# A change to a kernel

A Trainium2 kernel in raw Bass. Each change is traced through the code before it is run; then its result is given, and at the end why.

## The inputs

From the reference program:

~~~python
D_MODEL = 1024
BATCH = 1
SEQ = 512
DEPTH = 2
N_A = max(1, DEPTH // 2)
N_B = DEPTH - N_A
HGRN_HEADS = 8
HGRN_DK = D_MODEL // HGRN_HEADS
HGRN_DV = D_MODEL // HGRN_HEADS
HGRN_FDIM = HGRN_HEADS * HGRN_DK
HGRN_CHUNK = 16
SB_HEADS = 8
SB_HEAD_DIM = 128
SB_DIM = SB_HEADS * SB_HEAD_DIM
SB_QBLOCK = 128
PEER_HEADS = 4
PEER_NKEYS = 128
PEER_N = PEER_NKEYS * PEER_NKEYS
PEER_DK = 256
PEER_TOPK = 16
PEER_TOKEN_BLOCK = 128
NORM_EPS = 1e-6
DEPTH_2 = 1
CONV_CH = 512
CONV_WIDTH = 31
N_HEADS = 8
N_KV_HEADS = 2
HEAD_DIM = 64
WINDOW = 128
ATTN_BLOCK = 128
N_GROUPS = 4
EXPERTS_PER_GROUP = 8
N_EXPERTS = N_GROUPS * EXPERTS_PER_GROUP
EXPERT_TOP_K = 2
D_FF_EXPERT = 512
MOE_BLOCK = 128
Q_DIM = N_HEADS * HEAD_DIM
KV_DIM = N_KV_HEADS * HEAD_DIM
IN_COLS = 2 * CONV_CH + Q_DIM + 2 * KV_DIM + 2 * D_MODEL
_drawn_inputs = setup_inputs
def setup_inputs(seed=0):
    out = dict(first_inputs(seed))
    for name, value in second_inputs(seed + 1).items():
        if name != "x":
            out[name + "_2"] = value
    return out
def setup_inputs(seed=0):
    import zlib
    import numpy as np
    out = dict(_drawn_inputs(seed))
    spreads = {}
    factors = {'norm_mix_g': 3.157,
     'norm_ffn_g': 3.292,
     'hgrn_onorm_g': 2.845,
     'kv_ada_b': 3.149,
     'kv_norm_g': 3.787,
     'ln_conv_g_2': 2.969,
     'ln_conv_b_2': 3.198,
     'sinks_2': 3.951,
     'b_expert_2': 9.667,
     'b_group_2': 3.629}
    for name, (base, spread) in spreads.items():
        noise = np.random.default_rng([zlib.crc32(name.encode()), seed]).standard_normal(out[name].shape)
        drawn = base * np.exp(spread * noise) if base else spread * noise
        out[name] = __import__('jax').numpy.asarray(drawn.astype(out[name].dtype))
    for name, factor in factors.items():
        out[name] = (out[name] * factor).astype(out[name].dtype)
    return out
~~~

## The kernel

This version passes the check below. Parts that the changes do not touch are left out, as marked.

~~~python
import concourse.bass as bass
from concourse import mybir
from contextlib import ExitStack
F32 = mybir.dt.float32
I32 = mybir.dt.int32
U32 = mybir.dt.uint32
ALU = mybir.AluOpType
ACT = mybir.ActivationFunctionType
AXIS_X = mybir.AxisListType.X
P = 128
D = 1024
SEQ = 512
TT = SEQ // P
KD = D // P
# ... lines 15 to 24 left out
def build_program(nc, A, out):
    ctx = ExitStack()
    with ctx:
        sems = {}
        def sem(name):
            if name not in sems:
                sems[name] = ctx.enter_context(nc.semaphore(name))
            return sems[name]
# ... lines 33 to 44 left out
        def mem(name, off, *dims, parts=(0, P), dt=None):
            pat, step = [], 1
            for d in reversed(dims):
                if isinstance(d, tuple):
                    pat.append([d[0], d[1]])
                    step = d[0] * d[1]
                else:
                    pat.append([step, d])
                    step *= d
            ap = bass.AP(arena, parts[0] * WORDS + layout[name] + off, [[WORDS, parts[1]]] + pat[::-1])
            return ap if dt is None else ap.bitcast(dt)
        def bank(b, off=0, *dims, parts=(0, P)):
            pat, step = [], 1
            for d in reversed(dims or (512,)):
                if isinstance(d, tuple):
                    pat.append([d[0], d[1]])
                    step = d[0] * d[1]
                else:
                    pat.append([step, d])
                    step *= d
            return bass.AP(psum, parts[0] * 4096 + b * 512 + off, [[4096, parts[1]]] + pat[::-1])
        ident = mem("ident", 0, P)
        ones = mem("ones", 0, P)
# ... lines 68 to 71 left out
        COL_SS, COL_RMS, COL_RSTD = 56, 60, 64
# ... lines 73 to 84 left out
        for hf in range(2):
# ... lines 86 to 94 left out
        for hf in range(2):
# ... lines 96 to 101 left out
        for hf in range(2):
# ... lines 103 to 139 left out
        def slot_free(sp, i):
# ... lines 141 to 146 left out
            else:
                hf = i >= marks["hgrn_in1"]
                sp.wait_ge(sem("a_pe"), a_pe(hf, A_LAST_USE[hf][i - marks[f"hgrn_in{int(hf)}"]]))
# ... lines 150 to 153 left out
        def w_arrived(pe, i):
# ... lines 155 to 167 stand in the diff
                chained[who] += 1
                ins.then_inc(sem(f"chain_{who}"), 1)
                eng.wait_ge(sem(f"chain_{who}"), chained[who])
            return link
# ... lines 172 to 175 left out
        H = lambda t, n0=0, n=D: mem("h", t * D + n0, n)
        MOD0 = dict(g1=("moda", 0), sh2=("moda", 1), sc2=("moda", 3), g2=("moda", 5))
        MOD1 = dict(g1=("moda", 0), sh2=("moda", 1), sc2=("moda", 3), g2=("t", 2))
        MODC = lambda n, k=0, w=1: mem("tiny", dict(shkv=0, sckv=8, sh1=16, sc1=24, sh1_0=64, sc1_0=72)[n] + k, w)
# ... lines 180 to 190 left out
        def setup_pool(pool):
# ... lines 192 to 194 left out
                               pattern=[[-1, P]], channel_multiplier=1).then_inc(sem("ident"), 1)
# ... lines 196 to 205 left out
            pool.wait_ge(sem("ident"), 1)
# ... lines 207 to 219 left out
                link(pool.tensor_copy(mem("cols", 72, 32, parts=(32 * q, 32)), mem("ident", 32 * q, 32, parts=(32 * q, 32))))
# ... lines 221 to 238 left out
        def setup_act(act):
            for at, n, row in ((0, 16, A["kv_ada_b"]), (16, 16, A["ada_b"][1, 0:2 * D]),
                               (32, 8, A["kv_norm_g"]), (40, 8, A["norm_mix_g"][1]), (96, 8, A["hgrn_onorm_g"][0])):
                act.dma_start(STAGED(at, n), row.rearrange("(k p) -> k p", p=P)).then_inc(sem("staged"), 16)
            x_half(act, 0)
            act.dma_start(KEYS_RAW, KEYS0).then_inc(sem("keys_in"), 16)
            act.dma_start(mem("r1", 0, 2 * D, parts=(0, 1)), A["norm_ffn_g"].rearrange("(a l) n -> a (l n)", a=1))\
                .then_inc(sem("gains_in"), 16)
            act.wait_ge(sem("columns"), 1)
            act.activation(mem("tiny", 104, KD), mem("tiny", 48, KD), ACT.Silu).then_inc(sem("c_silu"), 1)
            act.wait_ge(sem("lb"), 1)
            act.activation(mem("cols", COL_LB, 8), mem("cols", COL_L0, 8), ACT.Sigmoid).then_inc(sem("lb"), 1)
            act.wait_ge(sem("consts"), 1)
        def setup_dve(dve):
            dve.wait_ge(sem("turned_columns"), 1)
            dve.tensor_copy(mem("tiny", 0, 104), bank(0, 0, 104)).then_inc(sem("columns"), 1)
            dve.wait_ge(sem("columns"), 1)
            dve.tensor_tensor(mem("cols", COL_L0, 8), mem("tiny", 56, 8), mem("tiny", 88, 8), ALU.subtract)\
               .then_inc(sem("lb"), 1)
            dve.wait_ge(sem("c_silu"), 1)
            dve.tensor_copy(mem("tiny", 128, KD, 32), mem("tiny", 104, (1, KD), (0, 32))).then_inc(sem("c_silu"), 1)
            dve.wait_ge(sem("lb"), 2)
            dve.tensor_scalar(mem("cols", COL_OMLB, 8), mem("cols", COL_LB, 8), -1.0, 1.0, ALU.mult, ALU.add)
            dve.wait_ge(sem("consts"), 1)
        def setup_pe(pe):
            pe.wait_ge(sem("ident"), 1)
            pe.wait_ge(sem("staged"), 160)
            pe.transpose(bank(0, 0, 104), STAGED(0, 104), mem("ident", 0, 104, parts=(0, 104))).then_inc(sem("turned_columns"), 1)
            pe.wait_ge(sem("c_silu"), 2)
            pe.wait_ge(sem("consts"), 1)
        def last_norm_act(act):
            for t in range(TT):
                act.wait_ge(sem("combined"), 2 * (t + 1))
                act.activation(mem("t", 2 * D, D), H(t), ACT.Square,
                               accum_out=mem("cols", COL_SS + t, 1)).then_inc(sem("norm_sq"), 1)
                act.wait_ge(sem("norm_sq"), t + 1)
                act.activation(mem("cols", COL_RMS + t, 1), mem("cols", COL_SS + t, 1), ACT.Sqrt, scale=1.0 / D,
                               bias=col(COL_EPS)).then_inc(sem("norm_rms"), 1)
# ... lines 277 to 372 left out
                link(dve.tensor_tensor(oh[0], small(o_sel, (1, NSEL), (0, PK)), mem("iota", 0, (0, NSEL), (1, PK)), ALU.is_equal))
# ... lines 374 to 425 left out
            dve.tensor_copy(bank(XB0, 0, D), mem("r0", t % TT * D, D)).then_inc(sem("x_copied"), 1)
# ... lines 427 to 472 left out
                              mem("cols", 72, (0, GR), (0, GR), (1, 32)), ALU.mult).then_inc(sem("spread"), 1)
# ... lines 474 to 494 left out
        four = lambda name: [f"{name}{i}" for i in range(4)]
# ... lines 496 to 558 left out
        def mod_acc_dve(dve, j, link):
# ... lines 560 to 567 left out
            for k in range(1, KD):
                ins = dve.scalar_tensor_tensor(MOD_ACC(j), MOD_W(j)[:, k, :], C_COL(k), MOD_ACC(j), ALU.mult, ALU.add)
# ... lines 570 to 594 left out
        def mod_out_dve(dve, j, link):
# ... lines 596 to 600 left out
            if j in ROW_NO:
                dve.wait_ge(sem(f"mod_bias{j % 4}"), 16 * sum(i <= j and i % 4 == j % 4 for i in ROW_NO))
                ins = dve.scalar_tensor_tensor(MOD_ROW(j), bank(4 + j % 2, 0, 512, parts=(0, 1)), float(is_scale), MOD_ROW(j),
# ... lines 604 to 820 left out
            def out(i, c, b):
                w_arrived(pe, marks["hgrn_out0"] + c)
                did(matmuls(pe, bank(b), lambda k: head("X", k, i * P, P), lambda k: wslot(marks["hgrn_out0"] + c)[:, k, :], KD))
# ... lines 824 to 1156 left out
            def added(i, c, b):
                on_pe(f"o{i + 2 * c}")
                link(dve.tensor_tensor(bank(b), bank(b), mod(MOD0["g1"], 512 * c, 512), ALU.mult))
                return dve.tensor_tensor(H(i, 512 * c, 512), H(i, 512 * c, 512), bank(b), ALU.add)
# ... lines 1161 to 1163 left out
                link(dve.scalar_tensor_tensor(XN(i), H(i), mem("cols", COL_RSTD + i, 1), mod(MOD0["sc2"]), ALU.mult, ALU.mult))
# ... lines 1165 to 1259 left out
                link(dve.scalar_tensor_tensor(XN(t), H(t), mem("cols", COL_RSTD + t, 1), mod(rows["sc2"]), ALU.mult, ALU.mult))
# ... lines 1261 to 1348 left out
        def block_act(act, hf):
# ... lines 1350 to 1370 left out
            for k in range(KD):
                if k % 2 == 0:
                    on_pe(f"turn{k // 2}")
                did(act.activation(XA(hf, k), bank(k // 2, (k % 2) * 256, 256), ACT.Identity,
                                   scale=MODC("sckv", k), bias=MODC("shkv", k)))
# ... lines 1376 to 1434 left out
        CW, CC = 31, 4
        PADW = CW - 1 + SEQ
# ... lines 1437 to 1442 left out
        C_SMALL = CC * PADW + 10 * P
        CCOL = lambda c, r, n=1: mem("r6", C_SMALL + c * CROWS + r, n)
# ... lines 1445 to 1450 stand in the diff
        X6 = lambda hf, k, o=0, n=256: mem("r1", hf * 2 * D + k * 256 + o, n)
# ... lines 1452 to 1456 left out
        GA = lambda m, o=0, n=256: mem("r5", 2 * D + m * 256 + o, n)
# ... lines 1458 to 1464 stand in the diff
# ... lines 1465 to 1472 left out
        C_PE = [(four("turn") + ["g0", "g1", "a0", "a1", "q0", "q1", "kk", "vv"] + heads
# ... lines 1474 to 1480 stand in the diff
                 for norms, heads, last in (
                     (["sq5_0", "rms5_0", "sq5_1", "rms5_1", "sq6_0", "rms6_0", "sq6_1", "rms6_1"], apart(ACT_HEADS),
# ... lines 1483 to 1495 stand in the diff
# ... lines 1496 to 1505 left out
        def second_pe(pe, hf):
            on_act = lambda name: pe.wait_ge(sem("c_act"), c_act(hf, name))
            on_dve = lambda name: pe.wait_ge(sem("c_dve"), c_dve(hf, name))
            did = lambda ins: ins.then_inc(sem("c_pe"), 1)
            def turned_both(src):
                for b in range(4):
                    for k in (2 * b, 2 * b + 1):
                        for i in range(2):
                            last = pe.transpose(bank(b, (k % 2) * 256 + i * P, P), src(2 * hf + i, k), ident)
                    did(last)
# ... lines 1516 to 1542 left out
                pe.wait_ge(sem("c_dve"), c_dve(0, "lg1"))
# ... lines 1544 to 1656 left out
            if hf:
                def out(i, c):
# ... lines 1659 to 1679 stand in the diff
# ... lines 1680 to 1682 left out
# ... lines 1683 to 1690 stand in the diff
                did(matmuls(pe, bank(i, 0, NL), lambda k: GA(k, i * P, P), ROUTER, KD))
            yield
        def second_act(act, hf):
            on_pe = lambda name: act.wait_ge(sem("c_pe"), c_pe(hf, name))
            on_dve = lambda name: act.wait_ge(sem("c_dve"), c_dve(hf, name))
            on_self = lambda name: act.wait_ge(sem("c_act"), c_act(hf, name))
            did = lambda ins: ins.then_inc(sem("c_act"), 1)
            def rms(i, name, junk="r1"):
                t = 2 * hf + i
                did(act.activation(mem(junk, t * D, D), H(t), ACT.Square, accum_out=mem("cols", COL_SS + t, 1)))
                on_self(f"sq{name}{i}")
                did(act.activation(mem("cols", COL_RMS + t, 1), mem("cols", COL_SS + t, 1), ACT.Sqrt, scale=1.0 / D,
                                   bias=col(COL_EPS)))
            if hf:
                act.wait_ge(sem("c_dve"), c_dve(0, "lg1"))
# ... lines 1706 to 1717 left out
                act.activation(mem("r6", C_SMALL, CC * CROWS), bank(0, 0, CC * CROWS), ACT.Copy).then_inc(sem("conv_cols"), 1)
# ... lines 1719 to 1790 left out
# ... lines 1791 to 1802 stand in the diff
                rms(i, "7_", "r0")
# ... lines 1804 to 1812 left out
        def second_dve(dve, hf, link):
            on_pe = lambda name: dve.wait_ge(sem("c_pe"), c_pe(hf, name))
            on_act = lambda name: dve.wait_ge(sem("c_act"), c_act(hf, name))
            on_self = lambda name: dve.wait_ge(sem("c_dve"), c_dve(hf, name))
            did = lambda ins: ins.then_inc(sem("c_dve"), 1)
            rstd = lambda t: link(dve.reciprocal(mem("cols", COL_RSTD + t, 1), mem("cols", COL_RMS + t, 1)))
            def taps(seg):
                done = sum(n for s, n in TAP_SEGS[hf].items() if s < seg)
                for q in range(done, done + TAP_SEGS[hf].get(seg, 0)):
# ... lines 1822 to 1825 left out
                    else:
                        dve.wait_ge(sem("tap"), hf * len(TAPS) + q - CC + 1)
                        ins = dve.scalar_tensor_tensor(Y2(hf, c), CV(c, 256 * hf + i, 256), CCOL(c, i), Y2(hf, c), ALU.mult, ALU.add)
# ... lines 1829 to 1834 stand in the diff
                dve.memset(V_2(0), 0.0)
                dve.drain().then_inc(sem("conv_pad"), 1)
# ... lines 1837 to 1841 left out
                did(dve.scalar_tensor_tensor(H(t), H(t), mem("cols", COL_RSTD + t, 1), FINAL_ROW, ALU.mult, ALU.mult))
# ... lines 1843 to 1846 left out
                did(dve.tensor_scalar(mem("r0", t * D, D), H(t), mem("cols", COL_RSTD + t, 1), None, ALU.mult))
# ... lines 1848 to 1865 left out
            for b in range(2):
                on_pe(f"a{b}")
                on_act(f"g{b}")
                did(dve.tensor_tensor(mem("r6", 2 * b * PADW + CW - 1 + 256 * hf, (PADW, 2), 256), bank(2 + b, 0, 2, 256),
                                      mem("r0", hf * 2 * D + 2 * b * 256, 2, 256), ALU.mult))
# ... lines 1871 to 1876 stand in the diff
# ... lines 1877 to 1930 left out
            for b in range(4):
# ... lines 1932 to 1934 left out
# ... lines 1935 to 1940 stand in the diff
                rstd(t)
                did(dve.scalar_tensor_tensor(mem("r0", t * D, D), H(t), mem("cols", COL_RSTD + t, 1), FFN_ROW, ALU.mult, ALU.mult))
            if hf:
# ... lines 1944 to 1954 stand in the diff
                    add = dve.tensor_tensor(H(g % 2, 512 * (g // 2), 512), H(g % 2, 512 * (g // 2), 512), bank(g), ALU.add)
# ... lines 1956 to 1961 left out
# ... lines 1962 to 1970 stand in the diff
            act.wait_ge(sem("b_act"), b_act(1, "sc3"))
            got = lambda ins: ins.then_inc(sem("c_const"), 16)
            got(act.dma_start(mem("moda", 3 * D, 512, parts=(0, CW)), A["w_dw_2"][0].rearrange("w a c -> w (a c)")))
            for i, name in enumerate(("b_dw_2", "ln_conv_g_2", "ln_conv_b_2")):
                got(act.dma_start(mem("moda", 3 * D, 512, parts=(CW + i, 1)), A[name][0:1]))
# ... lines 1976 to 1987 stand in the diff
# ... lines 1988 to 2007 left out
        def rows_pe(pe):
# ... lines 2009 to 2039 left out
        def rows_act(act):
# ... lines 2041 to 2043 left out
            for w in range(TILES // 2):
# ... lines 2045 to 2054 left out
                for s in range(STEPS):
# ... lines 2056 to 2063 left out
                    for _ in range(segs_at(w, s)):
# ... lines 2065 to 2072 stand in the diff
                mod_acc_dve(dve, j, link)
# ... lines 2074 to 2134 left out
        def rows_pool(pool):
# ... lines 2136 to 2155 left out
        TOPE, FF = 2, 512
        SLOTS, MOST = 32, SEQ // 32
# ... lines 2158 to 2162 left out
        def zero_slots(pool):
            link = linker(pool, "pool")
            pool.wait_ge(sem("acc_used"), TILES)
            link(pool.memset(ZEROS, 0.0))
# ... lines 2167 to 2252 stand in the diff
        def e_slot(e, m):
# ... lines 2254 to 2265 left out
        YB = lambda b, parts=(0, P): mem("moda", (640, 3 * D)[b], 256, parts=parts)
# ... lines 2267 to 2275 stand in the diff
            for q in qs:
                e, m = EXPERT_ORDER[q]
                if q == 0:
                    sp.wait_ge(sem("u_used"), U_ALL(TILES - 1))
                    sp.wait_ge(sem("v_used"), V_ALL(TILES - 1))
                if (e, m) == (1, 1):
                    sp.wait_ge(sem("c_act"), c_act(1, "silu"))
                    sp.wait_ge(sem("c_pe"), c_pe(1, "ga3"))
                if (e, m) == (1, 2):
                    sp.wait_ge(sem("c_act"), c_act(1, "silu"))
                if (e, m) == (2, 0):
# ... lines 2287 to 2293 stand in the diff
        def experts_pe(pe):
            def placed():
                for t in range(TT):
                    for q in range(4):
                        last = pe.matmul(bank(1, 0, 256, parts=quarter(q)), lhsT=PLACED(t), rhs=mem("r0", t * D + q * 256, 256),
# ... lines 2299 to 2305 stand in the diff
                for m in range(2):
# ... lines 2307 to 2315 left out
                    pe.wait_ge(sem("one_hot"), g + 2)
# ... lines 2317 to 2331 left out
            pe.sem_inc(sem("x_mm"), 1)
            pe.wait_ge(sem("y_out"), total + 1)
            pe.sem_inc(sem("y_mm"), 1)
        def block_pairs(eng):
            eng.wait_ge(sem("paired"), 1)
            return eng.value_load(m2(M_PAIRS, 1, dt=I32)[0:1], min_val=NE // 2, max_val=MAXB // 2)
        def experts_act(act):
            n = block_pairs(act)
            with act.Fori(0, n) as i:
# ... lines 2341 to 2347 stand in the diff
            def one_hot():
                dve.tensor_scalar(TO_SLOT(), TO_SLOT(), -float(SLOTS), None, ALU.add)
# ... lines 2350 to 2357 stand in the diff
            link(dve.tensor_scalar(m2(M_PAIRS, 1), m2(M_INC + NE - 1, 1), 1.0, None, ALU.add))
# ... lines 2359 to 2368 stand in the diff
                    dve.wait_ge(sem("gate_up_mm"), 2 * i + (b + 1))
# ... lines 2370 to 2372 left out
                    dve.transpose(HT(), HM((1, NF), (NF, SLOTS))).then_inc(sem("hT"), 1)
                    dve.wait_ge(sem("x_mm"), 2 * i + (b + 2))
                    transposed()
                    equal().then_inc(sem("equal"), 1)
                    dve.wait_ge(sem("equal"), 2 * i + (b + 1))
                    one_hot()
                    dve.wait_ge(sem("y_mm"), 2 * i + (b + 1))
                    dve.wait_ge(sem(f"y_stored{b}"), i * 64 + 16)
                    dve.tensor_copy(YB(b), bank(4, 0, 256)).then_inc(sem("y_out"), 1)
        def experts_pool(pool):
            for b in range(2):
                pool.dma_start(mem("moda", 1536 + 64 * b, 64, parts=(0, 1)),
                               A["g_final_2"].rearrange("(a n) -> a n", a=1)[:, 0:64]).then_inc(sem(f"y_stored{b}"), 16)
            for b in range(2):
                pool.wait_ge(sem(f"y_stored{b}"), 16)
            pool.wait_ge(sem("cleared"), 16 * N_CLEAR)
# ... lines 2389 to 2400 left out
        def combine_pool(pool):
            for i in range(TT * TOPE):
# ... lines 2403 to 2410 stand in the diff
                dve.scalar_tensor_tensor(H(t), H(t), mem("cols", COL_RSTD + t, 1), LAST_ROW, ALU.mult, ALU.mult)\
                   .then_inc(sem("norm_xn"), 1)
            dve.wait_ge(sem("g_in"), 16)
            for t in range(TT):
                dve.wait_ge(sem(f"y_back{t}"), 16 * TOPE)
# ... lines 2416 to 2420 left out
                                             ALU.mult, ALU.add).then_inc(sem("combined"), 1)
# ... lines 2422 to 2436 stand in the diff
            setup_sp(sp)
            load_weights(sp)
            expert_weights_sp(sp, range(3, 3 * NE))
            for t in range(TT):
                sp.wait_ge(sem("norm_xn"), t + 1)
                sp.dma_start(out[0, t * P:(t + 1) * P, :], H(t)).then_inc(sem("stored"), 16)
# ... lines 2443 to 2470 stand in the diff
    "peer_subkeys", "peer_u", "peer_v", "final_norm_g", "g_mix_2", "w_in_2", "w_dw_2", "b_dw_2",
# ... lines 2472 to 2489 left out
~~~

## The check

Each version is built for the chip and then run in the instruction-level simulator with its race detector on. The run must end, and the outputs must be finite and agree with the reference within bounds. A version can fail by a data race, a semaphore race, a deadlock, NaN or inf, wrong values, a read of memory that it has not written, or a refusal by the build. The simulator fills memory that was never written with NaN and refuses most reads of bytes that still belong to an earlier tile.

## Change 1, to the kernel above

~~~diff
--- before.py
+++ after.py
@@ -155,13 +155,6 @@
             same = [j for j in range(i % 2, i + 1, 2) if (j in BESIDE_GATHERS) == (i in BESIDE_GATHERS)]
             n = len(same) + sum(c in same for c in (marks["attn_out0"], marks["attn_out1"]))
             pe.wait_ge(w_ready(i), 16 * n)
-        ENG = ("pe", "act", "dve", "pool")
-        def enter(eng, n):
-            if n:
-                for e in ENG:
-                    eng.wait_ge(sem(f"left_{e}"), n)
-        def leave(eng, who):
-            eng.drain().then_inc(sem(f"left_{who}"), 1)
         chained = {"dve": 0, "act": 0, "pool": 0}
         def linker(eng, who):
             def link(ins):
@@ -1445,6 +1438,7 @@
         st2 = lambda off, h, n=2: mem("r6", C_SMALL + 136 + (h % 2) * 64 + off, n)
         SINKS = lambda h=0, n=1: mem("r6", C_SMALL + 264 + h, n)
         MIX2C = lambda k=0, n=1: mem("r6", C_SMALL + 272 + k, n)
+        FFN2C = lambda *dims: mem("r6", C_SMALL + 280, *dims)
         CONV_ROWS = mem("moda", 3 * D, 512, parts=(0, CROWS))
         SQ2 = lambda c: mem("moda", 3 * D + c * 256, 256)
         FINAL_ROW, FFN_ROW, LAST_ROW = (mem("moda", i * D, D) for i in range(3))
@@ -1458,7 +1452,7 @@
         HEAD = lambda h: (64 * (h // 4), 64)
         NGRP, EPG = 4, 8
         NE = NGRP * EPG
-        NL = NGRP + NE
+        NL = EPG + NE
         LOGITS = lambda t: m2(M_LG + t * NL, NL)
         ATT2 = [(j, h) for j in range(AH + 2) for h in (j - 2, j - 1, j)]
         def by_head2(order):
@@ -1474,7 +1468,7 @@
                  + middle + four("mc") + last)
                 for heads, middle, last in ((apart(PE_HEADS), four("ma") + ["ln1", "ln2"], four("o") + four("turn7_") + ["lg0", "lg1"]),
                                             (beside(PE_HEADS, 1), ["ln1", "ma0", "ma1", "ln2", "ma2", "ma3"],
-                                             ["o0", "o2", "o1", "o3", "turn7_0", "turn7_1", "lg0", "turn7_2", "turn7_3", "lg1"]))]
+                                             ["o0", "o2", "o1", "turn7_00", "turn7_10", "o3", "turn7_01", "turn7_11", "lg0", "lg1"]))]
         C_ACT = [(norms + [f"x6_{k}" for k in range(KD)]
                   + ["g0", "g1", "q0", "q1", "kk", "vv"] + heads + four("ysq") + ["lnrms", "silu"]
                   + last)
@@ -1483,13 +1477,14 @@
                       ["sq7_0", "rms7_0", "sq7_1", "rms7_1"] + [f"x7_{k}" for k in range(KD)]),
                      (["sq5_0", "rms5_0", "sq6_0", "rms6_0", "sq5_1", "rms5_1", "sq6_1", "rms6_1"],
                       [n for n in beside(ACT_HEADS, 3) if n[:2] != "ga"] + four("ga") + four("sc"),
-                      ["sq7_0", "rms7_0", "x7_4", "x7_5", "sq7_1", "rms7_1", "x7_6", "x7_7"]))]
+                      ["x7_00", "x7_10", "sq7_0", "rms7_0", "x7_01", "sq7_1", "rms7_1"]))]
         C_DVE = [(norms + ["cv0", "cv1"]
                   + by_head2(((1, "sec"), (0, "fs"), (0, "fm"))) + middle + four("mc")
-                  + last + ["lg0", "lg1"])
+                  + last)
                  for norms, middle, last in (
-                     (["h5_0", "h5_1", "raw0", "raw1"], four("ma") + ["cen", "nrm"], ["h0", "h1", "xn0", "xn1"]),
-                     (["h5_0", "raw0", "h5_1", "raw1"], ["cen", "ma0", "ma1", "nrm", "ma2", "ma3"], ["h0", "xn0", "h1", "xn1"]))]
+                     (["h5_0", "h5_1", "raw0", "raw1"], four("ma") + ["cen", "nrm"], ["h0", "h1", "xn0", "xn1", "lg0", "lg1"]),
+                     (["h5_0", "raw0", "h5_1", "raw1"], ["cen", "ma0", "ma1", "nrm", "ma2", "ma3"],
+                      ["p0", "p1", "h0", "xn0", "h1", "x7_11", "rs3", "lg0", "lg1"]))]
         c_pe, c_act, c_dve = by_half(C_PE), by_half(C_ACT), by_half(C_DVE)
         LN_BANKS = ((0, 1), (2, 4))
         C_LAST_USE = ["g1", "a1", "q1", "vv", "gc1", "gc3", "ga1", "ga3", "ma3", "mc3", "o1", "o3"]
@@ -1659,21 +1654,26 @@
                     if i == 0:
                         w_arrived(pe, first + 10 + c)
                     did(matmuls(pe, bank(2 * i + c), lambda k: GC(k, i * P, P), lambda k: wslot(first + 10 + c)[:, k, :], KD))
-                def turned_7(i):
-                    on_dve(f"xn{i}")
-                    for a in range(2):
-                        for j in range(4):
-                            last = pe.transpose(bank(4 + 2 * i + a, j * P, P), mem("r0", (2 + i) * D + (4 * a + j) * P, P), ident)
-                        did(last)
+                def turned_7(i, c):
+                    on_dve(("p0", "p1", "h0", "h1")[2 * c + i])
+                    for j in range(4):
+                        last = pe.transpose(bank(4 + 2 * i + c, j * P, P), H(2 + i, (4 * c + j) * P, P), ident)
+                    did(last)
                 def logits(i):
-                    on_act(("x7_5", "x7_7")[i])
+                    if i:
+                        on_dve("x7_11")
+                    else:
+                        on_act("x7_01")
                     did(matmuls(pe, bank(i, 0, NL), lambda k: GA(k, i * P, P), ROUTER, KD))
-                for c in range(2):
-                    for i in range(2):
-                        out(i, c)
-                turned_7(0)
+                out(0, 0)
+                out(1, 0)
+                out(0, 1)
+                turned_7(0, 0)
+                turned_7(1, 0)
+                out(1, 1)
+                turned_7(0, 1)
+                turned_7(1, 1)
                 logits(0)
-                turned_7(1)
                 logits(1)
                 return
             for g in range(4):
@@ -1683,8 +1683,8 @@
                 did(matmuls(pe, bank(g), lambda k: GC(k, (g % 2) * P, P), lambda k: wslot(i)[:, k, :], KD))
                 yield
             yield
-            on_dve("xn1")
-            turned_both(lambda t, k: mem("r0", t * D + k * P, P))
+            on_dve("h1")
+            turned_both(lambda t, k: H(t, k * P, P))
             yield
             on_act("x7_7")
             for i in range(2):
@@ -1791,12 +1791,16 @@
             for i in range(8):
                 yield
             if hf:
-                for i in range(2):
-                    on_dve(f"h{i}")
-                    rms(i, "7_", "r0")
-                    for a in range(2):
-                        on_pe(f"turn7_{2 * i + a}")
-                        did(act.activation(mem("r5", 2 * D + 4 * a * 256 + i * P, (256, 4), P), bank(4 + 2 * i + a, 0, 4, P), ACT.Copy))
+                def copied_7(i, c):
+                    on_pe(f"turn7_{i}{c}")
+                    did(act.activation(mem("r5", 2 * D + 4 * c * 256 + i * P, (256, 4), P), bank(4 + 2 * i + c, 0, 4, P), ACT.Copy))
+                copied_7(0, 0)
+                copied_7(1, 0)
+                on_dve("h0")
+                rms(0, "7_", "r0")
+                copied_7(0, 1)
+                on_dve("h1")
+                rms(1, "7_", "r0")
                 return
             for i in range(2):
                 on_dve(f"h{i}")
@@ -1829,6 +1833,9 @@
                     ins.then_inc(sem("tap"), 1)
             if hf == 0:
                 dve.wait_ge(sem("c_const"), 16 * C_LOADS)
+                dve.memset(m2(M_ROUTER + NGRP, (NL, KD), EPG - NGRP), 0.0)
+                link(dve.memset(m2(M_ROUTER + KD * NL + NGRP, EPG - NGRP), -3e38))
+                dve.tensor_tensor(m2(M_ROUTER, KD, NL), m2(M_ROUTER, KD, NL), FFN2C((1, KD), (0, NL)), ALU.mult)
                 dve.wait_ge(sem("window"), 1)
                 dve.memset(mem("r6", 0, (PADW, CC), CW - 1), 0.0)
                 dve.memset(K_2(0, P), 0.0)
@@ -1871,6 +1878,8 @@
                 yield
             for i in range(3) if hf else range(1, 11):
                 taps(7 + i)
+                if (hf, i) == (1, 0):
+                    choose_dve(dve, 0, 2, link)
                 yield
             for j in range(AH + 2):
                 h = j - 1
@@ -1935,6 +1944,9 @@
                 link(dve.tensor_tensor(GC(2 * b, 0, 512), GC(2 * b, 0, 512), bank(b), ALU.mult))
                 did(dve.tensor_tensor(GC(2 * b, 0, 512), GC(2 * b, 0, 512), GA(2 * b, 0, 512), ALU.add))
                 yield
+            def logits(i):
+                t = 2 * hf + i
+                did(dve.scalar_tensor_tensor(LOGITS(t), bank(i, 0, NL), mem("cols", COL_RSTD + t, 1), RB, ALU.mult, ALU.add))
             def normed_7(i):
                 t = 2 * hf + i
                 on_act(f"rms7_{i}")
@@ -1944,11 +1956,22 @@
                 def added(i, c):
                     on_pe(f"o{2 * i + c}")
                     return dve.tensor_tensor(H(2 + i, 512 * c, 512), H(2 + i, 512 * c, 512), bank(2 * i + c), ALU.add)
-                added(0, 0)
-                added(1, 0)
+                did(added(0, 0))
+                did(added(1, 0))
+                did(added(0, 1))
+                normed_7(0)
+                did(added(1, 1))
+                on_pe("turn7_11")
+                did(dve.tensor_copy(mem("r5", 2 * D + 4 * 256 + P, (256, 4), P), bank(7, 0, 4, P)))
+                on_act("rms7_1")
+                did(dve.reciprocal(mem("cols", COL_RSTD + 3, 1), mem("cols", COL_RMS + 3, 1)))
                 for i in range(2):
-                    did(added(i, 1))
-                    normed_7(i)
+                    on_pe(f"lg{i}")
+                    on_self("rs3")
+                    logits(i)
+                    on_self(f"lg{i}")
+                    choose_dve(dve, 2 + i, 1, link)
+                return
             else:
                 for g in range(4):
                     on_pe(f"o{g}")
@@ -1962,9 +1985,9 @@
             yield
             for i in range(2):
                 on_pe(f"lg{i}")
-                did(dve.tensor_tensor(LOGITS(2 * hf + i), bank(i, 0, NL), RB, ALU.add))
-            yield
-        C_LOADS = 12
+                logits(i)
+            yield
+        C_LOADS = 13
         def second_loads(act):
             act.wait_ge(sem("b_dve"), b_dve(1, "xn1"))
             act.wait_ge(sem("b_pe"), b_pe(1, "sc3"))
@@ -1976,12 +1999,13 @@
             got(act.dma_start(FINAL_ROW, A["final_norm_g"].rearrange("(a n) -> a n", a=1).broadcast_to([P, D])))
             got(act.dma_start(FFN_ROW, A["g_ffn_2"][0:1].broadcast_to([P, D])))
             got(act.dma_start(MIX2C(0, KD), A["g_mix_2"][0].rearrange("(k p) -> p k", p=P), allow_slow_non_contiguous=True))
+            got(act.dma_start(FFN2C(KD), A["g_ffn_2"][0].rearrange("(k p) -> p k", p=P), allow_slow_non_contiguous=True))
             got(act.dma_start(SINKS(0, AH), A["sinks_2"][0:1].broadcast_to([P, AH])))
             got(act.dma_start(m2(M_ROUTER, (NL, KD), NGRP), A["w_group_2"][0].rearrange("(k p) n -> p k n", p=P),
                               allow_slow_non_contiguous=True))
-            got(act.dma_start(m2(M_ROUTER + NGRP, (NL, KD), NE), A["w_expert_2"][0].rearrange("(k p) n -> p k n", p=P)))
+            got(act.dma_start(m2(M_ROUTER + EPG, (NL, KD), NE), A["w_expert_2"][0].rearrange("(k p) n -> p k n", p=P)))
             got(act.dma_start(m2(M_ROUTER + KD * NL, NGRP), A["b_group_2"][0:1].broadcast_to([P, NGRP])))
-            got(act.dma_start(m2(M_ROUTER + KD * NL + NGRP, NE), A["b_expert_2"][0:1].broadcast_to([P, NE])))
+            got(act.dma_start(m2(M_ROUTER + KD * NL + EPG, NE), A["b_expert_2"][0:1].broadcast_to([P, NE])))
         STEPS = 4 * NS
         SEGS = 35
         seg_step = lambda i: (1 + int(i * 1.35) if i < 13 else 19 + int((i - 13) * 1.4) if i < 23 else 32 + int((i - 23) * 1.2))
@@ -2065,8 +2089,7 @@
                         next(block)
             for _ in second_act(act, 1):
                 pass
-        def rows_dve(dve):
-            link = linker(dve, "dve")
+        def rows_dve(dve, link):
             block = first_dve(dve, 0, link)
             next(block)
             for j in range(4):
@@ -2167,86 +2190,95 @@
             for i in range(N_CLEAR):
                 pool.dma_start(y_slots[i * P:(i + 1) * P, :], ZEROS).then_inc(sem("cleared"), 16)
         m2 = lambda off, *dims, dt=None: mem("moda", 4 * D + off, *dims, dt=dt)
-        (M_LG, M_GP, M_GM, M_GI, M_GF, M_OG, M_PG, M_EI, M_EM, M_EX, M_EXF, M_W, M_ID) = (
-            1800, 160, 192, 224, 256, 260, 276, 280, 312, 344, 376, 384, 392)
+        (M_LG, M_GS, M_GM, M_GI, M_GF, M_OG, M_PG, M_EI, M_EM, M_EX, M_EXF, M_W, M_ID) = (
+            1840, 160, 192, 224, 256, 260, 276, 280, 312, 344, 376, 384, 392)
         (M_OH, M_A, M_CNT, M_NB, M_INC, M_BS, M_PB, M_DEST, M_DSTI, M_NBI, M_BSI, M_TOT, M_D1, M_R) = (
             400, 656, 784, 816, 848, 880, 912, 1040, 1048, 1056, 1088, 1120, 1124, 1128)
         M_ROUTER = 1472
         ROUTER = lambda k: m2(M_ROUTER + k * NL, NL)
         RB = m2(M_ROUTER + KD * NL, NL)
-        M_ENDI = 1408
         M_BIG = 1152
+        def choose_dve(dve, t0, n, link):
+            T = range(t0, t0 + n)
+            for t in T:
+                last = dve.max(m2(M_GM + t * 8, 8), m2(M_LG + t * NL, EPG))
+            link(last)
+            for t in T:
+                last = dve.max_index(m2(M_GI + t * 8, 8, dt=U32), m2(M_GM + t * 8, 8), m2(M_LG + t * NL, EPG))
+            link(last)
+            link(dve.tensor_copy(m2(M_GF + t0, n), m2(M_GI + t0 * 8, (8, n), dt=U32)))
+            link(dve.tensor_tensor(m2(M_OG + t0 * NGRP, n, NGRP), m2(M_GF + t0, (1, n), (0, NGRP)), mem("iota", 0, (0, n), (1, NGRP)),
+                                   ALU.is_equal))
+            link(dve.tensor_tensor(m2(M_BIG + t0 * NE, n, NGRP, EPG), m2(M_LG + t0 * NL + EPG, (NL, n), (EPG, NGRP), (1, EPG)),
+                                   m2(M_OG + t0 * NGRP, (NGRP, n), (1, NGRP), (0, EPG)), ALU.mult))
+            link(dve.tensor_reduce(m2(M_EI + t0 * EPG, n, EPG), m2(M_BIG + t0 * NE, (NE, n), (1, EPG), (EPG, NGRP)), AXIS_X, ALU.add))
+            for t in T:
+                last = dve.max(m2(M_EM + t * 8, 8), m2(M_EI + t * 8, 8))
+            link(last)
+            for t in T:
+                last = dve.max_index(m2(M_EX + t * 8, 8, dt=U32), m2(M_EM + t * 8, 8), m2(M_EI + t * 8, 8))
+            link(last)
+            link(dve.tensor_copy(m2(M_EXF + t0 * TOPE, n, TOPE), m2(M_EX + t0 * 8, (8, n), (1, TOPE), dt=U32)))
+            link(dve.scalar_tensor_tensor(m2(M_ID + t0 * TOPE, n, TOPE), m2(M_GF + t0, (1, n), (0, TOPE)), float(EPG),
+                                          m2(M_EXF + t0 * TOPE, n, TOPE), ALU.mult, ALU.add))
+            link(dve.tensor_tensor(m2(M_OH + t0 * TOPE * NE, n * TOPE, NE), m2(M_ID + t0 * TOPE, (1, n * TOPE), (0, NE)),
+                                   mem("iota", 0, (0, n * TOPE), (1, NE)), ALU.is_equal))
+            dve.tensor_tensor(m2(M_A + t0 * NE, n, NE), m2(M_OH + t0 * TOPE * NE, (TOPE * NE, n), NE),
+                              m2(M_OH + (t0 * TOPE + 1) * NE, (TOPE * NE, n), NE), ALU.add).then_inc(sem("chosen"), 1)
+        A2 = lambda t, n: m2(M_A + t * NE, n * NE)
+        PREFIX = lambda t, n: bank(4, t * NE, n * NE)
         def route2_pe(pe):
-            pe.wait_ge(sem("chosen"), 1)
-            pe.matmul(bank(4, 0, TT * NE), lhsT=mem("before", 0, P), rhs=m2(M_A, TT * NE), start=True, stop=False,
-                      skip_group_check=True)
+            pe.wait_ge(sem("chosen"), 2)
+            pe.matmul(PREFIX(0, 3), lhsT=mem("before", 0, P), rhs=A2(0, 3), start=True, stop=False, skip_group_check=True)
             for t in range(TT):
-                last = pe.matmul(bank(4, (t + 1) * NE, (TT - t) * NE), lhsT=ones, rhs=m2(M_A, (TT - t) * NE), start=False,
-                                 stop=t == TT - 1, skip_group_check=True)
-            last.then_inc(sem("counted"), 1)
+                n = min(3, TT - t)
+                pe.matmul(PREFIX(t + 1, n), lhsT=ones, rhs=A2(0, n), start=False, stop=False, skip_group_check=True)
+            pe.wait_ge(sem("chosen"), 3)
+            pe.matmul(PREFIX(3, 1), lhsT=mem("before", 0, P), rhs=A2(3, 1), start=False, stop=True, skip_group_check=True)
+            pe.matmul(PREFIX(TT, 1), lhsT=ones, rhs=A2(3, 1), start=False, stop=True, skip_group_check=True).then_inc(sem("counted"), 1)
         def route2_act(act):
+            act.wait_ge(sem("g_shift"), 1)
             act.dma_start(LAST_ROW, A["g_final_2"].rearrange("(a n) -> a n", a=1).broadcast_to([P, D])).then_inc(sem("g_in"), 16)
-            act.wait_ge(sem("g_shift"), 1)
-            act.activation(m2(M_BIG, TT * NGRP), m2(M_BIG, TT * NGRP), ACT.Exp).then_inc(sem("g_exp"), 1)
+            act.activation(m2(M_GS, TT * NGRP), m2(M_GS, TT * NGRP), ACT.Exp).then_inc(sem("g_exp"), 1)
             act.wait_ge(sem("g_shift"), 2)
             act.activation(m2(M_D1, TT), m2(M_D1, TT), ACT.Exp).then_inc(sem("g_exp"), 1)
-        def route2_dve(dve):
-            link = linker(dve, "dve")
-            link(dve.memset(m2(M_GP, TT, EPG), -3e38))
-            link(dve.tensor_copy(m2(M_GP, (EPG, TT), NGRP), m2(M_LG, (NL, TT), NGRP)))
-            for t in range(TT):
-                last = dve.max(m2(M_GM + t * 8, 8), m2(M_GP + t * EPG, EPG))
-            link(last)
-            for t in range(TT):
-                last = dve.max_index(m2(M_GI + t * 8, 8, dt=U32), m2(M_GM + t * 8, 8), m2(M_GP + t * EPG, EPG))
-            link(last)
-            dve.tensor_tensor(m2(M_BIG, TT, NGRP), m2(M_LG, (NL, TT), NGRP), m2(M_GM, (8, TT), (0, NGRP)), ALU.subtract)\
+        def last_rows_pool(pool):
+            pool.wait_ge(sem("c_dve"), c_dve(1, "rs3"))
+            pool.scalar_tensor_tensor(mem("r0", 3 * D, D), H(3), mem("cols", COL_RSTD + 3, 1), FFN_ROW, ALU.mult, ALU.mult)\
+                .then_inc(sem("last_rows"), 1)
+        def route2_dve(dve, link):
+            dve.tensor_tensor(m2(M_GS, TT, NGRP), m2(M_LG, (NL, TT), NGRP), m2(M_GM, (8, TT), (0, NGRP)), ALU.subtract)\
                .then_inc(sem("g_shift"), 1)
-            link(dve.tensor_copy(m2(M_GF, TT), m2(M_GI, (8, TT), dt=U32)))
-            link(dve.tensor_tensor(m2(M_OG, TT, NGRP), m2(M_GF, (1, TT), (0, NGRP)), mem("iota", 0, (0, TT), (1, NGRP)), ALU.is_equal))
-            dve.wait_ge(sem("g_exp"), 1)
-            link(dve.tensor_reduce(m2(M_PG, TT), m2(M_BIG, TT, NGRP), AXIS_X, ALU.add))
+            dve.tensor_tensor(m2(M_D1, TT), m2(M_EM + 1, (8, TT)), m2(M_EM, (8, TT)), ALU.subtract).then_inc(sem("g_shift"), 1)
+            dve.wait_ge(sem("counted"), 1)
+            link(dve.tensor_tensor(mem("moda", 3 * D + 256, TT, SLOTS), bank(4, 0, (NE, TT), (0, SLOTS)), mem("iota", 0, (0, TT), (1, SLOTS)),
+                                   ALU.is_equal))
+            dve.tensor_tensor(ONE_HOT, mem("moda", 3 * D + 256, TT, SLOTS), m2(M_A, (NE, TT), (0, SLOTS)), ALU.mult)\
+               .then_inc(sem("one_hot"), 1)
+            link(dve.tensor_scalar(m2(M_CNT, NE), bank(4, TT * NE, NE), 1.0, SLOTS - 1.0, ALU.max, ALU.add))
+            link(dve.tensor_copy(m2(M_BSI, NE, dt=U32), m2(M_CNT, NE)))
+            link(dve.tensor_single_scalar(m2(M_NBI, NE, dt=U32), m2(M_BSI, NE, dt=U32), 5, ALU.logical_shift_right))
+            link(dve.tensor_copy(m2(M_NB, NE), m2(M_NBI, NE, dt=U32)))
+            link(dve.tensor_tensor_scan(m2(M_INC, NE), mem("ones", 0, NE), m2(M_NB, NE), 0.0, ALU.mult, ALU.add))
+            link(dve.tensor_tensor(m2(M_BS, NE), m2(M_INC, NE), m2(M_NB, NE), ALU.subtract))
+            dve.tensor_copy(m2(M_BSI, NE, dt=I32), m2(M_BS, NE))
+            dve.tensor_copy(m2(M_TOT, 1, dt=I32), m2(M_INC + NE - 1, 1)).then_inc(sem("blocks"), 1)
+        def shares_dve(dve, link):
+            dve.wait_ge(sem("g_exp"), 2)
+            link(dve.tensor_reduce(m2(M_PG, TT), m2(M_GS, TT, NGRP), AXIS_X, ALU.add))
             link(dve.reciprocal(m2(M_PG, TT), m2(M_PG, TT)))
-            link(dve.tensor_tensor(m2(M_BIG, TT, NGRP, EPG), m2(M_LG + NGRP, (NL, TT), (EPG, NGRP), (1, EPG)),
-                                   m2(M_OG, (NGRP, TT), (1, NGRP), (0, EPG)), ALU.mult))
-            link(dve.tensor_reduce(m2(M_EI, TT, EPG), m2(M_BIG, (NE, TT), (1, EPG), (EPG, NGRP)), AXIS_X, ALU.add))
-            for t in range(TT):
-                last = dve.max(m2(M_EM + t * 8, 8), m2(M_EI + t * 8, 8))
-            link(last)
-            for t in range(TT):
-                last = dve.max_index(m2(M_EX + t * 8, 8, dt=U32), m2(M_EM + t * 8, 8), m2(M_EI + t * 8, 8))
-            link(last)
-            link(dve.tensor_copy(m2(M_EXF, TT, TOPE), m2(M_EX, (8, TT), (1, TOPE), dt=U32)))
-            link(dve.scalar_tensor_tensor(m2(M_ID, TT, TOPE), m2(M_GF, (1, TT), (0, TOPE)), float(EPG), m2(M_EXF, TT, TOPE),
-                                          ALU.mult, ALU.add))
-            link(dve.tensor_tensor(m2(M_OH, TT * TOPE, NE), m2(M_ID, (1, TT * TOPE), (0, NE)), mem("iota", 0, (0, TT * TOPE), (1, NE)),
-                                   ALU.is_equal))
-            dve.tensor_tensor(m2(M_A, TT, NE), m2(M_OH, (TOPE * NE, TT), NE), m2(M_OH + NE, (TOPE * NE, TT), NE), ALU.add)\
-               .then_inc(sem("chosen"), 1)
-            dve.tensor_tensor(m2(M_D1, TT), m2(M_EM + 1, (8, TT)), m2(M_EM, (8, TT)), ALU.subtract).then_inc(sem("g_shift"), 1)
-            dve.wait_ge(sem("g_exp"), 2)
             link(dve.tensor_scalar(m2(M_R, TT), m2(M_D1, TT), 1.0, None, ALU.add))
             link(dve.reciprocal(m2(M_R, TT), m2(M_R, TT)))
             link(dve.tensor_tensor(m2(M_R, TT), m2(M_R, TT), m2(M_PG, TT), ALU.mult))
             dve.tensor_copy(m2(M_W, (TOPE, TT)), m2(M_R, TT))
             dve.tensor_tensor(m2(M_W + 1, (TOPE, TT)), m2(M_R, TT), m2(M_D1, TT), ALU.mult)
-            dve.wait_ge(sem("counted"), 1)
-            link(dve.tensor_copy(m2(M_CNT, NE), bank(4, TT * NE, NE)))
-            link(dve.tensor_scalar(m2(M_EI, MOST), mem("iota", 0, MOST), float(SLOTS), None, ALU.mult))
-            link(dve.tensor_tensor(m2(M_BIG, NE, MOST), m2(M_CNT, (1, NE), (0, MOST)), m2(M_EI, (0, NE), (1, MOST)), ALU.is_gt))
-            link(dve.tensor_reduce(m2(M_NB, NE), m2(M_BIG, NE, MOST), AXIS_X, ALU.add))
-            link(dve.tensor_scalar(m2(M_NB, NE), m2(M_NB, NE), 1.0, None, ALU.max))
-            link(dve.tensor_tensor_scan(m2(M_INC, NE), mem("ones", 0, NE), m2(M_NB, NE), 0.0, ALU.mult, ALU.add))
-            link(dve.tensor_tensor(m2(M_BS, NE), m2(M_INC, NE), m2(M_NB, NE), ALU.subtract))
-            dve.tensor_copy(m2(M_NBI, NE, dt=I32), m2(M_NB, NE))
-            dve.tensor_copy(m2(M_BSI, NE, dt=I32), m2(M_BS, NE))
-            dve.tensor_copy(m2(M_ENDI, NE, dt=I32), m2(M_INC, NE))
-            dve.tensor_copy(m2(M_TOT, 1, dt=I32), m2(M_INC + NE - 1, 1))
+        def slots_dve(dve, link):
             link(dve.scalar_tensor_tensor(m2(M_PB, TT, NE), m2(M_BS, (0, TT), (1, NE)), float(SLOTS), bank(4, 0, TT, NE),
                                           ALU.mult, ALU.add))
             link(dve.tensor_tensor(m2(M_BIG, TT, TOPE, NE), m2(M_OH, TT, TOPE, NE), m2(M_PB, (NE, TT), (0, TOPE), (1, NE)), ALU.mult))
             link(dve.tensor_reduce(m2(M_DEST, TT * TOPE), m2(M_BIG, TT * TOPE, NE), AXIS_X, ALU.add))
             dve.tensor_copy(m2(M_DSTI, TT * TOPE, dt=U32), m2(M_DEST, TT * TOPE))
+            link(dve.tensor_scalar(TO_SLOT(), m2(M_DEST, TT * TOPE), -float(SLOTS), None, ALU.add))
         GATE_AT, UP_AT, DOWN_AT = ("r2", "r5", "w0"), ("r3", "r6", "w1"), ("r4", "r1")
         GATE_UP = lambda e, k, j: mem(GATE_AT[e % 3], k * FF + j * P, (REG, 2), P)
         DOWN = lambda e, f, q: mem(DOWN_AT[e % 2], f * D + q * 256, 256)
@@ -2267,9 +2299,9 @@
         M_PAIRS = 1132
         ONE_HOT = mem("moda", 896, TT, SLOTS)
         PLACED = lambda t: mem("moda", 896 + t * SLOTS, SLOTS)
-        EQUAL = mem("moda", 1024, TT * TOPE, SLOTS)
-        EQUAL_K = lambda k: mem("moda", 1024 + k * SLOTS, (TOPE * SLOTS, TT), SLOTS)
-        TO_SLOT = lambda *dims: mem("moda", 1280, *(dims or (TT * TOPE,)))
+        EQUAL = mem("moda", 3 * D + 256, TT * TOPE, SLOTS)
+        EQUAL_K = lambda k: mem("moda", 3 * D + 256 + k * SLOTS, (TOPE * SLOTS, TT), SLOTS)
+        TO_SLOT = lambda *dims: mem("moda", 3 * D + 512, *(dims or (TT * TOPE,)))
         EARLY = [(0, 0), (0, 1), (0, 2), (1, 1), (1, 2), (2, 0), (2, 1), (1, 0)]
         EXPERT_ORDER = EARLY + [(2, 2)] + [(e, m) for e in range(3, NE) for m in range(3)]
         def expert_weights_sp(sp, qs):
@@ -2287,7 +2319,7 @@
                     sp.wait_ge(sem("c_pe"), c_pe(1, "o3"))
                 if (e, m) == (1, 0):
                     sp.wait_ge(sem("c_dve"), c_dve(1, "lg1"))
-                    sp.wait_ge(sem("c_act"), c_act(1, "x7_7"))
+                    sp.wait_ge(sem("c_act"), c_act(1, "x7_01"))
                 if e >= 2 and (m == 2 or e >= 3):
                     sp.wait_ge(sem("expert_done"), e - (1 if m == 2 else 2))
                 sp.dma_start(mem(e_slot(e, m), 0, KD * FF), (eg, eu, ed)[m][e]).then_inc(sem(f"expert_{e_slot(e, m)}"), 16)
@@ -2299,7 +2331,9 @@
                                          start=t == 0, stop=t == TT - 1, skip_group_check=True)
                 last.then_inc(sem("x_mm"), 1)
             pe.wait_ge(sem("one_hot"), 1)
+            pe.wait_ge(sem("last_rows"), 1)
             placed()
+            pe.wait_ge(sem("blocks"), 1)
             for e in range(NE):
                 nb = pe.value_load(m2(M_NBI + e, 1, dt=I32)[0:1], min_val=1, max_val=MOST)
                 bs = pe.value_load(m2(M_BSI + e, 1, dt=I32)[0:1], min_val=0, max_val=MAXB - 1)
@@ -2341,7 +2375,7 @@
                 for b in range(2):
                     act.wait_ge(sem("gate_up_mm"), 2 * i + (b + 1))
                     act.activation(SG, bank(2, 0, P), ACT.Silu).then_inc(sem("silu"), 1)
-        def experts_dve(dve):
+        def experts_dve(dve, link):
             def equal():
                 return dve.tensor_tensor(EQUAL, TO_SLOT((1, TT * TOPE), (0, SLOTS)), mem("iota", 0, (0, TT * TOPE), (1, SLOTS)),
                                          ALU.is_equal)
@@ -2350,8 +2384,9 @@
                 dve.tensor_tensor(ONE_HOT, EQUAL_K(0), EQUAL_K(1), ALU.add).then_inc(sem("one_hot"), 1)
             def transposed():
                 dve.transpose(XBT(), bank(1, 0, (1, KD), (KD, SLOTS))).then_inc(sem("xbT"), 1)
-            link = linker(dve, "dve")
-            link(dve.tensor_copy(TO_SLOT(), m2(M_DEST, TT * TOPE)))
+            dve.wait_ge(sem("x_mm"), 1)
+            transposed()
+            slots_dve(dve, link)
             link(equal())
             one_hot()
             dve.sem_inc(sem("y_out"), 1)
@@ -2359,10 +2394,7 @@
             link(dve.tensor_copy(m2(M_PAIRS + 1, 1, dt=U32), m2(M_PAIRS, 1)))
             dve.tensor_single_scalar(m2(M_PAIRS, 1, dt=U32), m2(M_PAIRS + 1, 1, dt=U32), 1, ALU.logical_shift_right)\
                .then_inc(sem("paired"), 1)
-            dve.wait_ge(sem("x_mm"), 1)
-            transposed()
-            link(equal())
-            one_hot()
+            shares_dve(dve, link)
             n = block_pairs(dve)
             with dve.Fori(0, n) as i:
                 for b in range(2):
@@ -2403,8 +2435,7 @@
                 pool.indirect_dma_start(BACK(i), None, y_slots,
                                         bass.IndirectOffsetOnAxis(ap=m2(M_DSTI + i, 1, dt=U32), axis=0))\
                     .then_inc(sem(f"y_back{i // TOPE}"), 16)
-        def combine_dve(dve):
-            link = linker(dve, "dve")
+        def combine_dve(dve, link):
             def normed(t):
                 dve.wait_ge(sem("norm_rms"), t + 1)
                 link(dve.reciprocal(mem("cols", COL_RSTD + t, 1), mem("cols", COL_RMS + t, 1)))
@@ -2422,15 +2453,6 @@
                 if t:
                     normed(t - 1)
             normed(TT - 1)
-        nothing = lambda eng: None
-        PHASES = []
-        def phase(pe=nothing, act=nothing, dve=nothing, pool=nothing):
-            PHASES.append(dict(pe=pe, act=act, dve=dve, pool=pool))
-        phase(lambda pe: (setup_pe(pe), rows_pe(pe)), lambda act: (setup_act(act), rows_act(act)),
-              lambda dve: (setup_dve(dve), rows_dve(dve)), lambda pool: (setup_pool(pool), rows_pool(pool)))
-        phase(route2_pe, route2_act, route2_dve)
-        phase(experts_pe, lambda act: (experts_act(act), last_norm_act(act)), lambda dve: (experts_dve(dve), combine_dve(dve)),
-              lambda pool: (experts_pool(pool), combine_pool(pool)))
         block = ctx.enter_context(nc.Block())
         @block.sync
         def _(sp):
@@ -2443,28 +2465,32 @@
             sp.wait_ge(sem("stored"), 16 * TT)
         @block.tensor
         def _(pe):
-            for n, p in enumerate(PHASES):
-                enter(pe, n)
-                p["pe"](pe)
-                leave(pe, "pe")
+            setup_pe(pe)
+            rows_pe(pe)
+            route2_pe(pe)
+            experts_pe(pe)
         @block.scalar
         def _(act):
-            for n, p in enumerate(PHASES):
-                enter(act, n)
-                p["act"](act)
-                leave(act, "act")
+            setup_act(act)
+            rows_act(act)
+            route2_act(act)
+            experts_act(act)
+            last_norm_act(act)
         @block.vector
         def _(dve):
-            for n, p in enumerate(PHASES):
-                enter(dve, n)
-                p["dve"](dve)
-                leave(dve, "dve")
+            link = linker(dve, "dve")
+            setup_dve(dve)
+            rows_dve(dve, link)
+            route2_dve(dve, link)
+            experts_dve(dve, link)
+            combine_dve(dve, link)
         @block.gpsimd
         def _(pool):
-            for n, p in enumerate(PHASES):
-                enter(pool, n)
-                p["pool"](pool)
-                leave(pool, "pool")
+            setup_pool(pool)
+            rows_pool(pool)
+            last_rows_pool(pool)
+            experts_pool(pool)
+            combine_pool(pool)
 _INS = [
     "x", "c", "ada_w", "ada_b", "norm_mix_g", "norm_ffn_g", "hgrn_w_in", "hgrn_lb_logits", "hgrn_onorm_g",
     "hgrn_w_out", "kv_ada_w", "kv_ada_b", "kv_norm_g", "kv_w", "sb_w_q", "sb_w_out", "peer_w_q",
~~~

### Trace

1. Hunks in diff order.
- `enter`/`leave` and the phase list go, and with them every drain and every `left_*` wait between rows, routing and experts.
- `FFN2C` is new in r6 at `C_SMALL + 280`. NL goes from 36 to 40.
- The C_PE, C_ACT and C_DVE lists for half 1 are renamed.
- PE transposes raw `H` and logits get `rstd` afterwards. Act and DVE share the copies into r5.
- The router is padded and scaled by the gain. C_LOADS becomes 13.
- `choose_dve` runs three times. `route2_pe` has split prefixes.
- `last_rows_pool` moves xn of row 3 to GpSimd.
- The block 0 one-hot moves into routing. EQUAL and TO_SLOT move to moda 3D+256 and 3D+512. `slots_dve` and `shares_dve` run later.
- One DVE linker is shared by all parts.

2. Space in moda. ROUTER spans 4D+1472 to +1792, RB to +1832, LG +1840 to +2000, so the end is 6096. `("moda", 5)` shows that moda holds at least 6144 words. GS 160..176, GM 192..224 and GI 224..256 are disjoint. BIG needs 256 words, 1152..1408, under ROUTER. FFN2C ends at 3448 + 288 = 3736 in r6. These fit.

3. Loads. `got` runs for w_dw, three rows, FINAL, FFN, MIX2C, FFN2C, SINKS, two routers and two biases: 13, equal to C_LOADS. The pad columns 4..7 receive 0, and RB's pad receives -3e38 through a `link` before the multiply. The zero memset precedes that linked memset on DVE. Every router word is written: 4 + 4 pad + 32.

4. Does the algebra hold? The logits are (h · (g·W))·rstd + b, with g multiplied into ROUTER and `RSTD + t` in `logits`. That equals the old normalised product. Group maxima read eight entries, four of them about -3e38, which are finite and never chosen. The expert logits start at `LG + EPG`, matching the moved load.

5. Half 1 order. PE issues o0, o2, o1, turn7_00, turn7_10, o3, turn7_01, turn7_11, lg0, lg1, as listed. DVE does p0, p1, h0, xn0, h1, x7_11, rs3, lg0, lg1, also as listed.
- turn7_00 waits p0 and turn7_10 waits p1. Act copies both, waits h0 and makes rms7_0, which xn0 needs.
- o3 needs neither, so h1 follows, then turn7_11, x7_11 and rms7_1.
- No wait points backward, so there is no cycle.
- lg0 writes bank 0, whose o0 was read at p0. lg1 writes bank 1, read at h0. Both were waited by PE.
- lg1 also needs act's x7_10, which precedes x7_01, already waited in `logits(0)`.

6. Prefix sums. `chosen` reaches 2 after tiles 0..2 and 3 after tile 3. The first matmul clears bank 4 and writes columns 0..96. t=0 writes 32..128, t=1 64..160, t=2 96..160, t=3 128..160. Tile 3's column receives A2, A1, A0; the total receives A2, A1, A0 and finally A3. Columns first touched without `start` have clear bits and are overwritten, as the Trainium skill's page on PSUM describes. The values are right. Bank 4's earlier reader x7_00 precedes x7_01, already waited.

7. Blocks. count 0 gives max 1, plus 31 = 32, shifted to 1; count 33 gives 64, shifted to 2. BSI serves as scratch and is overwritten only after linked reads. `blocks` rides on the TOT copy, after NBI and BSI, and PE waits it before `value_load`.

8. One-hots. Block 0 uses the prefix of expert 0 times A of expert 0, which is right because expert 0's base is 0. ONE_HOT is rewritten only after `x_mm` 1. TO_SLOT starts at DEST - 32, so the next comparison selects block 1. `slots_dve` reads bank 4 inside a link before `sem_inc(sem("y_out"), 1)`. PE's y wait for the first block lies in left-out lines.

9. Exponentials. GS and D1 are written by DVE, waited by act through `g_shift` 1 and 2, and read back after `g_exp` 2 in `shares_dve`. LAST_ROW's DMA is behind `g_shift` 1, after every layer 2 DVE read; earlier contents of that row are not printed.

10. With the barriers gone, what protects FFN_ROW? It is `mem("moda", i * D, D)` with i = 1, words 1024..2047 on every partition. The new reader is
`pool.scalar_tensor_tensor(mem("r0", 3 * D, D), H(3), ..., FFN_ROW, ...)`, ending in `.then_inc(sem("last_rows"), 1)`.
Pool goes directly to `experts_pool`, whose first printed lines are
`pool.dma_start(mem("moda", 1536 + 64 * b, 64, parts=(0, 1)), ...)`.
For b = 0 this writes words 1536..1599 of partition 0, for b = 1 words 1600..1663. Both lie inside FFN_ROW. The waits on `y_stored` come only after both DMAs are issued.

11. Is there a wait between read and write? Only PE waits `last_rows`; Pool does not. The `rs3` wait precedes the read, so it orders DVE's xn0 read, not Pool's own. The old code read FFN_ROW on DVE and had a drain and `left_*` waits before these DMAs; both are gone.

12. Could queue order close it? The Trainium skill's GPSIMD page says completion of a Pool instruction gates whatever waits on its semaphore and does not hold back the next one. Partition 0 belongs to core 0, and descriptors come from a pair of cores; the page claims no order for a DMA behind a compute read. Elsewhere the code waits on its own work: `act.wait_ge(sem("b_act"), b_act(1, "sc3"))` before loads, and a link after the ZEROS memset. The write-after-read on 128 words is unordered by any printed line.

13. The remaining places. r0 row 3: act's junk square precedes rms7_1, then rs3, then Pool's write; PE's `placed` waits `last_rows`. YB(0) and ONE_HOT lie over FINAL_ROW, whose printed DVE read is long past. EQUAL and its scratch lie over SQ2, read by PE before the outputs. DSTI precedes linked work and `paired`. The r5 weight load waits lg1 and x7_01.

14. Weighing: arithmetic, counts and wait order look consistent. The one open place is Pool's DMA into FFN_ROW behind Pool's unfinished read. The forecast is a data race there, with doubt only in whether the detector takes Pool queue order as sufficient for a read before a DMA write.

Verdict before the run: it fails with a data race (chance of passing: 40 in 100).

### Result

The version was refused by the build.

~~~text
ValueError: I-17815: Engine Pool is invalid for TensorScalarPtr instruction. Must be DVE. A scalar_tensor_tensor runs only on the Vector engine (DVE), and the compiler refuses the program. Use nc.vector.scalar_tensor_tensor
  line 2513, in kernel: build_program(nc, args, out)
  line 2487, in build_program: @block.gpsimd
  line 2491, in _: last_rows_pool(pool)
  line 2247, in last_rows_pool: pool.scalar_tensor_tensor(mem("r0", 3 * D, D), H(3), mem("cols", COL_RSTD + 3, 1), FFN_ROW, ALU.mult, ALU.mult)\
~~~

## Trying a fix

The message says that `scalar_tensor_tensor` runs only on DVE. `last_rows_pool`, added by change 1, issues it on Pool for H(3), `COL_RSTD + 3` and `FFN_ROW`, so the build stops there. Two elementwise multiplies give the same product: `tensor_tensor` on Pool takes two tensors, and `mem` accepts `(0, D)`, which repeats the RSTD word D times. The second multiply reads the first one's output, so a link must stand between them. No other printed Pool line issues this instruction. The build stopped before the overlap of steps 10 to 12 could show: `experts_pool` sends DMAs to words 1536..1663 of moda, inside `FFN_ROW`, with no wait on Pool's read. This repair also supplies that wait. Keeping the work on Pool preserves the change's aim.

~~~diff
--- before.py
+++ after.py
@@ -2245,6 +2245,9 @@
         def last_rows_pool(pool):
             pool.wait_ge(sem("c_dve"), c_dve(1, "rs3"))
-            pool.scalar_tensor_tensor(mem("r0", 3 * D, D), H(3), mem("cols", COL_RSTD + 3, 1), FFN_ROW, ALU.mult, ALU.mult)\
+            link = linker(pool, "pool")
+            link(pool.tensor_tensor(mem("r0", 3 * D, D), H(3), mem("cols", COL_RSTD + 3, (0, D)), ALU.mult))
+            pool.tensor_tensor(mem("r0", 3 * D, D), mem("r0", 3 * D, D), FFN_ROW, ALU.mult)\
                 .then_inc(sem("last_rows"), 1)
+            pool.wait_ge(sem("last_rows"), 1)
         def route2_dve(dve, link):
             dve.tensor_tensor(m2(M_GS, TT, NGRP), m2(M_LG, (NL, TT), NGRP), m2(M_GM, (8, TT), (0, NGRP)), ALU.subtract)\
~~~

Both Pool instructions become plain two-input multiplies, linked through `chain_pool`, whose count goes on from the earlier linkers. `last_rows` still reaches 1 once, for PE and for Pool, and the DMAs into `FFN_ROW` now come after its last read. No memory is added. The risks are an ordering fault elsewhere that the removed barriers had covered, in left-out lines, and a refusal of the zero-step operand on Pool. Passing is somewhat more likely than not. Chance of passing: 64 in 100.

The patched version passed the check.

The run confirms that the build accepts the two multiplies with the zero-step operand and that values and waits pass; the patched version was not run on a chip. The patch cures the fault for the check and keeps the row on Pool, with one more instruction. Pool's wait gives up the overlap of its DMAs with the multiply. No run tested that wait alone, so the race of steps 10 to 12 is not proven.

## Why change 1 failed

An instruction must exist on the engine that issues it, whatever its shapes, waits and values. This rule comes from the build's message, which is enough to decide the case. Before change 1 the product was formed on DVE in `normed_7`, so the rule was kept, and the drain with the `left_*` waits separated that read of `FFN_ROW` from Pool's DMAs.

On a chip. The build refuses this version, so no program exists and nothing reaches a chip.

The trace in hindsight. Step 10 quoted the deciding line and asked only which bytes it shares with the later DMAs. That GpSimd may run it was assumed. The printed code gave the cue: every other printed `scalar_tensor_tensor` is issued on `dve`, and this product was on DVE before, in the form `did(dve.scalar_tensor_tensor(mem("r0", t * D, D), ...FFN_ROW...))`. The cue raises the question, and the build's rule answers it.

The race that the verdict forecast is a separate matter. The build stopped first, so no run shows it. The patched version has Pool wait on `last_rows` before its DMAs, which orders them after the read. Step 14 called this possible race the one open place, which is false: whether Pool has the instruction had not been looked at.

To carry over. When a change moves a compute instruction to another engine, check first that the instruction exists there, before tracing its operands and waits; `scalar_tensor_tensor` is refused on GpSimd and accepted only on the Vector engine.
